# A change to a kernel

A Trainium2 kernel in Tile. Each change is traced through the code before it is run; then its result is given, and at the end why.

## The inputs

From the reference program:

~~~python
D_MODEL = 1024
BATCH = 1
SEQ = 256
DEPTH = 2
GRID_W = 64
CTX_LEN = 256
N_MIXERS = 2
RET_HEADS = 4
RET_QK_DIM = D_MODEL // RET_HEADS
RET_V_DIM = 2 * D_MODEL // RET_HEADS
RET_CHUNK = 128
NAT_HEAD_DIM = 32
NAT_HEADS = D_MODEL // NAT_HEAD_DIM
NAT_WIN_ROWS = 8
NAT_WIN_COLS = 16
MLP_HIDDEN = 4 * D_MODEL
ROPE_BASE = 10000.0
LN_EPS = 1e-5
DN_ALPHA = (2.0 * DEPTH) ** 0.25
DN_BETA = (8.0 * DEPTH) ** -0.25
N_RET_LAYERS = (DEPTH + 1) // 2
N_NAT_LAYERS = DEPTH // 2
kernel_name = 'hybrid_retention_natten_dit'
_drawn_inputs = setup_inputs
def setup_inputs(seed: int = 0) -> dict:
    key = jax.random.key(seed)
    ks = jax.random.split(key, 17)
    f32 = jnp.float32
    def nrm(k, shape, scale):
        return jax.random.normal(k, shape, f32) * scale
    qk_w = RET_HEADS * RET_QK_DIM
    v_w = RET_HEADS * RET_V_DIM
    base_decay = jnp.log(-jnp.log(1.0 - 2.0 ** (-5.0 - jnp.arange(RET_HEADS, dtype=f32))))
    return {
        'x': nrm(ks[0], (BATCH, SEQ, D_MODEL), 1.0),
        'c': nrm(ks[1], (BATCH, D_MODEL), 1.0),
        'ctx': nrm(ks[2], (BATCH, CTX_LEN, D_MODEL), 1.0),
        'c_ctx': nrm(ks[3], (D_MODEL,), 1.0),
        'ada_w': nrm(ks[4], (DEPTH, D_MODEL, 6 * D_MODEL), 0.5 * D_MODEL ** -0.5),
        'ada_b': nrm(ks[5], (DEPTH, 6 * D_MODEL), 0.02),
        'ret_w_in': nrm(ks[6], (N_RET_LAYERS, D_MODEL, 2 * qk_w + 2 * v_w), D_MODEL ** -0.5),
        'ret_w_o': nrm(ks[7], (N_RET_LAYERS, v_w, D_MODEL), DN_BETA * v_w ** -0.5),
        'ret_decay': base_decay + nrm(ks[8], (N_RET_LAYERS, 2, RET_HEADS), 0.1),
        'nat_w_in': nrm(ks[9], (N_NAT_LAYERS, D_MODEL, 3 * D_MODEL), D_MODEL ** -0.5),
        'nat_w_o': nrm(ks[10], (N_NAT_LAYERS, D_MODEL, D_MODEL), DN_BETA * D_MODEL ** -0.5),
        'nat_rpb': nrm(ks[11], (N_NAT_LAYERS, NAT_HEADS, 2 * NAT_WIN_ROWS - 1, 2 * NAT_WIN_COLS - 1), 0.1),
        'mlp_w1': nrm(ks[12], (DEPTH, D_MODEL, MLP_HIDDEN), D_MODEL ** -0.5),
        'mlp_w2': nrm(ks[13], (DEPTH, MLP_HIDDEN, D_MODEL), DN_BETA * MLP_HIDDEN ** -0.5),
        'ln_g': 1.0 + nrm(ks[14], (DEPTH, 2, D_MODEL), 0.02),
        'ln_b': nrm(ks[15], (DEPTH, 2, D_MODEL), 0.02),
    }
def setup_inputs(seed=0):
    import zlib
    import numpy as np
    out = dict(_drawn_inputs(seed))
    spreads = {}
    factors = {'ada_b': 3.274, 'nat_rpb': 64.0}
    for name, (base, spread) in spreads.items():
        noise = np.random.default_rng([zlib.crc32(name.encode()), seed]).standard_normal(out[name].shape)
        drawn = base * np.exp(spread * noise) if base else spread * noise
        out[name] = jnp.asarray(drawn.astype(out[name].dtype))
    for name, factor in factors.items():
        out[name] = (out[name] * factor).astype(out[name].dtype)
    return out
~~~

## The kernel

This version passes the check below. Parts that the changes do not touch are left out, as marked.

~~~python
import math
from contextlib import ExitStack
import numpy as np
import concourse.bass as bass
import concourse.tile as tile
from concourse import mybir
from concourse._compat import with_exitstack
F32 = mybir.dt.float32
F32R = mybir.dt.float32r
AF = mybir.ActivationFunctionType
ALU = mybir.AluOpType
PSUM = bass.MemoryType.PSUM
DRAM = bass.MemoryType.DRAM
P = 128
D = 1024
KC = D // P
NT = 512
NLAT = 256
GRID_W = 64
RH = 4
DK = 256
DV = 512
NH = 32
HD = 32
HID = 4096
EPS = 1e-5
ALPHA = (2.0 * 2) ** 0.25
BIG = 1.0e30
CONST_COLS = {}
LINE = 16
def make_consts():
    f = np.float32
    parts = []
    def add(name, a):
        off = sum(p.shape[1] for p in parts)
        CONST_COLS[name] = (off, a.shape[1])
# ... lines 37 to 47 stand in the diff
            sel4[32 * j + i, i] = 1.0
    add("sel4", sel4)
    inv = f(1.0) / (f(10000.0) ** (np.arange(0, 128, 2, dtype=f) / f(128.0)))
    row = np.arange(NLAT // GRID_W).astype(f)
    col = np.arange(GRID_W).astype(f)
    inv2 = inv[p % 64]
    for nm, ax in (("row", row), ("col", col)):
        ang = (ax[None, :] * inv2[:, None]).astype(f)
# ... lines 56 to 61 stand in the diff
CONSTS, DIST = make_consts()
class InOrder:
    def __init__(self, tc, engine, on):
        self.tc, self.engine, self.on = tc, engine, on
    def __getattr__(self, name):
        f = getattr(self.engine, name)
        def call(*args, **kwargs):
            r = f(*args, **kwargs)
            return self.tc.keep_in_program_order(r) if self.on else r
        return call
class Rows:
    def __init__(self, tiles):
        self.tiles = tiles
    def __getitem__(self, at):
        p, k, cols = at
        return self.tiles[k][p, cols]
PIN = {"sync"}
@with_exitstack
def kernel_body(
    ctx: ExitStack,
    tc: tile.TileContext,
    x,
    c,
    ctx_in,
    c_ctx,
    ada_w,
    ada_b,
    ret_w_in,
    ret_w_o,
    ret_decay,
    nat_w_in,
    nat_w_o,
    nat_rpb,
    mlp_w1,
    mlp_w2,
    ln_g,
    ln_b,
    consts,
    dist,
    out,
):
    nc = tc.nc
    pe, act, dve, pool, sp = (
        InOrder(tc, getattr(nc, e), e in PIN)
        for e in ("tensor", "scalar", "vector", "gpsimd", "sync")
    )
    ec = ctx.enter_context
    WB = 5
    smp = ec(tc.tile_pool(name="smp", bufs=4))
    cpool = ec(tc.tile_pool(name="cpool", bufs=1))
    rawp = ec(tc.tile_pool(name="rawp", bufs=4))
    hip = ec(tc.tile_pool(name="hip", bufs=WB))
    lop = ec(tc.tile_pool(name="lop", bufs=WB))
    scp = ec(tc.tile_pool(name="scp", bufs=8))
    arena = ec(tc.tile_pool(name="arena", bufs=1))
    dram = ec(tc.tile_pool(name="dram", bufs=1, space=DRAM))
    psp = ec(tc.tile_pool(name="psp", bufs=8, space=PSUM))
    def small(pool_, n, tag, **kw):
        return pool_.tile([P, -(-n // LINE) * LINE], F32, tag=tag, **kw)[:, :n]
    uid = [0]
    def nm(s):
        uid[0] += 1
        return f"{s}_{uid[0]}"
    def bank(s="ps"):
        return psp.tile([P, 512], F32, tag="ps", name=nm(s))
    def slot(i, shape, dt, s):
        return arena.tile(shape, dt, tag=f"s{i}", name=nm(s))
    def scr(s, dt=F32):
        return scp.tile([P, 512], dt, tag="scr", name=nm(s))
# ... lines 131 to 141 left out
    def w_rows(wt, r0, nr, c0, ncol):
        specs.append((wt[r0 : r0 + nr, c0 : c0 + ncol], nr // P, ncol))
    WI, WO = ret_w_in[0], ret_w_o[0]
    for h in range(RH):
# ... lines 146 to 148 left out
        for u in range(2):
            w_rows(WI, 512 * u, 512, D + h * DK, DK)
        if h:
            for u in range(4):
                w_rows(WI, 256 * u, 256, 2 * D + h * DV, DV)
        for u in range(4):
            w_rows(WI, 256 * u, 256, 4 * D + h * DV, DV)
# ... lines 156 to 163 left out
            spec_w1(0, hf * 2048 + fp * 256)
        for half in range(2):
            for u in range(8):
                w_rows(mlp_w2[0], hf * 2048 + u * 256, 256, half * 512, 512)
    NW, NWO = nat_w_in[0], nat_w_o[0]
    def spec_nq(base, gp):
        for u in range(2):
            w_rows(NW, 512 * u, 512, base + gp * 256, 256)
    def spec_nv(half):
        for u in range(4):
            w_rows(NW, 256 * u, 256, 2 * D + half * 512, 512)
    for kind, i in (
        ("q", 0), ("k", 0), ("q", 1), ("v", 0), ("k", 1), ("k", 2), ("q", 2), ("v", 1), ("q", 3), ("k", 3)
    ):
        if kind == "v":
            spec_nv(i)
        else:
            spec_nq(D if kind == "k" else 0, i)
    for us_ in ((0, 1), (2, 3)):
        for half in range(2):
            for u in us_:
                w_rows(NWO, u * 256, 256, half * 512, 512)
    for fp in range(16):
        spec_w1(1, fp * 256)
    def spec_w2(u, half):
        w_rows(mlp_w2[1], u * 256, 256, half * 512, 512)
    scratch_units = set()
    for u in range(16):
        for half in range(2):
            if (u, half) == (10, 0):
                scratch_units.add(len(specs))
                spec_w2(13, 0)
            if (u, half) != (13, 0):
                spec_w2(u, half)
    units = []
    taken = [0]
    pending = []
    def fetch(n, in_scratch=False, at=None):
        for src, k, ncol in specs[len(units) : len(units) + max(n, 0)]:
            raw = rawp.tile([P, k, ncol], F32, tag="raw", name=nm("raw"))
            sp.dma_start(out=raw[:], in_=src.rearrange("(k p) n -> p k n", p=P))
            if in_scratch or len(units) in scratch_units:
                hi, lo = Rows([scr("hi", F32R) for _ in range(k)]), Rows([scr("lo", F32R) for _ in range(k)])
                for i in range(k):
                    act.copy(out=hi[:, i, :], in_=raw[:, i, :])
                    pending.append((lo[:, i, :], raw[:, i, :], hi[:, i, :]))
                units.append((hi, lo))
                continue
            if at is None:
                hi = hip.tile([P, k, ncol], F32R, tag="hi", name=nm("hi"))
                lo = lop.tile([P, k, ncol], F32R, tag="lo", name=nm("lo"))
            else:
                both = slot(at, [P, 2, k, ncol], F32R, "hilo")
                hi, lo = both[:, 0], both[:, 1]
            act.copy(out=hi[:], in_=raw[:])
            pending.append((lo[:], raw[:], hi[:]))
            units.append((hi, lo))
    def lows(n=100):
        for lo, raw, hi in pending[:n]:
            dve.tensor_sub(out=lo, in0=raw, in1=hi.bitcast(F32))
        del pending[:n]
    def take(n, ahead=WB, open_=0):
        first = taken[0]
        while len(units) < min(first + max(n, ahead), len(specs)):
            fetch(1)
            lows()
# ... lines 230 to 236 stand in the diff
    brow0 = scr("brow0")[:, :P]
    sp.dma_start(out=crow[0:8, :], in_=c.rearrange("a (k p) -> (a k) p", p=P))
    act.dma_start(out=crow[8:16, :], in_=c_ctx.rearrange("(k p) -> k p", p=P))
    act.dma_start(out=cst0[:], in_=consts[:, 0:NC0])
    act.dma_start(out=brow0[0:16, :], in_=ada_b[0][0 : 2 * D].rearrange("(r p) -> r p", p=P))
    def cv(name, p0=0, p1=P):
        o, w = CONST_COLS[name]
        if o < NC0:
            return cst0[p0:p1, o : o + w]
        return cst1[p0:p1, o - NC0 : o - NC0 + w]
    ident = cv("ident")
    lnT = cpool.tile([P, 2, 2, 2, KC], F32, tag="lnT", name="lnT")
# ... lines 249 to 254 stand in the diff
        pe.transpose(pc[:, 0:16], crow[0:16, :], ident[0:16, 0:16])
        act.activation(out=scol[:].rearrange("p a k -> p (a k)"), in_=pc[:, 0:16], func=AF.Silu)
        for t in range(2):
            dve.tensor_copy(
                out=cT[:, :, :, t], in_=scol[:, t, :].unsqueeze(2).broadcast_to([P, KC, 16])
            )
    def first_biases():
        pc = bank("pc")
        pe.transpose(pc[:, 0:16], brow0[0:16, :], ident[0:16, 0:16])
        for a in range(2):
            dve.tensor_scalar_add(out=bcol[:, a], in0=pc[:, 8 * a : 8 * a + 8], scalar1=float(a))
    def ln_rows():
# ... lines 267 to 277 stand in the diff
    misc = cpool.tile([P, 40], F32, tag="misc", name="misc")
    mhalf, onecol, lgm = misc[:, 0:1], misc[:, 1:34], misc[:, 36:40]
    dve.memset(mhalf[:], -0.5)
    lgn = cpool.tile([P, 2, 8], F32, tag="lgn", name="lgn")
    mods = {}
    for l in range(2):
        for w in range(2):
            mods[l, w] = cpool.tile([P, 2, KC, 2], F32, tag=f"mod{l}{w}", name=f"mod{l}{w}")
    RR = [cpool.tile([P, 2, D], F32, tag=f"R{t}", name=f"R{t}") for t in range(2)]
    R = [RR[t // 2][:, t % 2, :] for t in range(4)]
    NRR = 7
    HALFW = GRID_W // 2
    rpb_rows = dram.tile([64, NH, 2, NRR, HALFW], F32, tag="rpbr", name="rpb_rows")
    rpb_in = nat_rpb[0]
    rpb_neg = dram.tile([NH, 15, 31], F32, tag="rpbn", name="rpb_neg")
    def outside():
        neg = scr("neg")
        act.dma_start(out=neg[:NH, :465], in_=rpb_in.rearrange("h r c -> h (r c)"))
        pool.tensor_scalar_mul(out=neg[:NH, :465], in0=neg[:NH, :465], scalar1=-1.0)
        act.dma_start(out=rpb_neg[:].rearrange("h r c -> h (r c)"), in_=neg[:NH, :465])
        far = scr("far")
        pool.memset(far[:], BIG)
        dst = rpb_rows[:].rearrange("q (a h) b d c -> (q a) (h b d c)", a=2)
        for i in range(NH * NRR * GRID_W // 1024):
            sp.dma_start(out=dst[:, 512 * i : 512 * i + 512], in_=far[:])
    def shifted_biases(q):
        cs = min(max(q - 8, 0), GRID_W - 16)
        for b in range(2):
            c0, c1 = max(cs, HALFW * b), min(cs + 16, HALFW * (b + 1))
            if c0 < c1:
                src = rpb_neg[:, 4 : 4 + NRR, 15 - q + c0 : 15 - q + c1]
                sp.dma_start(out=rpb_rows[q][:, b, :, c0 - HALFW * b : c1 - HALFW * b], in_=src)
    pool.memset(onecol[:], 0.0)
    pool.memset(onecol[:, 1:2], 1.0)
    grow = {}
    for l in range(2):
        for w in range(2):
            grow[l, w] = dram.tile([2, D], F32, tag=f"grow{l}{w}", name=f"grow{l}{w}")
    def ada_load(l, k, offs):
        raw = rawp.tile([P, 2, 512], F32, tag="raw", name=nm("rawa"))
        w_ap = ada_w[l]
        sp.dma_start(
            out=raw[:],
            in_=bass.AP(
                w_ap.tensor,
                w_ap.offset + k * P * 6 * D + offs[0],
                [[6 * D, P], [offs[1] - offs[0], 2], [1, 512]],
            ),
# ... lines 326 to 332 stand in the diff
                out=brow[64 * i : 64 * i + 64, :nb],
                in_=bass.AP(ab.tensor, ab.offset + offs[i], [[nb, 2], [0, 32], [1, nb]]),
            )
        return brow
    def ada_mm(pr, k, nb, rhs):
        lhsT = cT[:, k, :, :].rearrange("p a t -> p (a t)")
        for j in range(4):
            pe.matmul(
                pr[32 * j : 32 * j + 32, 0:nb],
                lhsT=lhsT,
                rhs=rhs(j),
                start=(k == 0),
                stop=(k == KC - 1),
                tile_position=(0, 32 * j),
            )
    def ada_row(pr, brow, nb, p0=0, p1=P, row=None):
        if row is None:
# ... lines 350 to 370 stand in the diff
        if l == 1 or w == 0:
            return ada_load(l, n, offs)
        raw = rawp.tile([P, 2, 512], F32, tag="raw", name=nm("rawa"))
        w_ap = ada_w[l][256 * (n % 4) : 256 * (n % 4) + 256, offs[n // 4] : offs[n // 4] + 512]
        sp.dma_start(out=raw[:], in_=w_ap.rearrange("(k p) n -> p k n", p=P))
        return raw
    def weigh(acc, raw, t, k, first):
        col = scol[:, t, k : k + 1]
        if first:
# ... lines 380 to 396 stand in the diff
            due.pop(0)()
    def bg_stream():
        plan = []
        for l, w, part in (
            [(0, 0, 2), (0, 1, 0), (0, 1, 1), (0, 1, 2)]
            + [(1, 0, 0), (1, 0, 1), (1, 0, 2), (1, 1, 0), (1, 1, 1), (1, 1, 2)]
        ):
            sh, sc, g = 3 * w * D, (3 * w + 1) * D, (3 * w + 2) * D
            offs = (sh + 512 * part, sc + 512 * part) if part < 2 else (g, g + 512)
            for n in range(KC):
                plan.append((l, w, part, offs, n))
        nxt = bg_load(*plan[0])
        yield
        for step, (l, w, part, offs, n) in enumerate(plan):
            raw = nxt
# ... lines 412 to 436 stand in the diff
                for t in range(nt):
                    dve.on = n == 0 and (w, part) == (0, 0)
# ... lines 439 to 455 stand in the diff
    bg_max = [39]
    def bg(n=1):
        for _ in range(n):
            if bg_done[0] < bg_max[0]:
                flush()
                bg_done[0] += 1
                next(bgs, None)
    def bg_until(n):
        while bg_done[0] < n:
            bg()
    def load_gate(l, w, nt=2, eng=nc.scalar):
        G = cpool.tile([P, 2, D], F32, tag="G", name=nm("G"))
        gt = grow[l, w]
        for t in range(nt):
            eng.dma_start(out=G[:, t, :], in_=gt[t : t + 1, :].broadcast_to([P, D]))
        return G
    hTh = cpool.tile([P, KC, NT], F32R, tag="hTh", name="hTh")
    hTl = cpool.tile([P, KC, NT], F32R, tag="hTl", name="hTl")
    def hs(k, a, b):
        return hTh[:, k, a:b], hTl[:, k, a:b]
    def mod_pt(src, half):
        pt = bank("pt")
        for i in range(4):
            pe.transpose(pt[:, tsl(i)], src[:, tsl(4 * half + i)], ident)
        return pt
    def mod_aff(pt, half, t, A, B, on_act=None, halves=False):
        tmp = scr("aff")
        for i in range(4):
            k = 4 * half + i
            a, b = A[:, k, t // 2 : t // 2 + 1], B[:, k, t // 2 : t // 2 + 1]
            o, x_ = tmp[:, tsl(i)], pt[:, tsl(i)]
            if halves:
                o = o.rearrange("p (b r c) -> p b r c", b=2, r=2)
                x_ = x_.rearrange("p (r b c) -> p b r c", b=2, r=2)
            if not (half if on_act is None else on_act):
                dve.tensor_scalar(out=o, in0=x_, scalar1=a, scalar2=b, op0=ALU.mult, op1=ALU.add)
            else:
                act.activation(out=o, in_=x_, func=AF.Identity, scale=a, bias=b)
        return tmp
    def mod_split(tmp, half, t, eng, halves=False):
        ks = slice(4 * half, 4 * half + 4)
        if halves:
            hi, lo = (
                h[:, ks, :NLAT].rearrange("p k (b r) -> p k b r", b=2)[:, :, :, 64 * t : 64 * t + 64]
                for h in (hTh, hTl)
            )
            split(tmp[:].rearrange("p (k b r) -> p k b r", k=4, b=2), hi, lo, eng)
            return
        split(tmp[:].rearrange("p (k t) -> p k t", k=4), hTh[:, ks, tsl(t)], hTl[:, ks, tsl(t)], eng)
    def modulate(src, t, A, B):
        pts = [mod_pt(src, half) for half in range(2)]
        for half in range(2):
            tmp = mod_aff(pts[half], half, t, A, B)
            mod_split(tmp, half, t, pool if t % 2 == 0 else dve)
    def fold(l_ln, i_ln, l, w):
        flush()
        AB = smp.tile([P, 2, KC, 2], F32, tag="AB", name=nm("AB"), bufs=1)
        m = mods[l, w]
        g = lnT[:, 0, l_ln, i_ln, :].unsqueeze(2).broadcast_to([P, KC, 2])
        b = lnT[:, 1, l_ln, i_ln, :].unsqueeze(2).broadcast_to([P, KC, 2])
        pool.tensor_mul(out=AB[:, 0], in0=m[:, 1], in1=g)
        pool.tensor_mul(out=AB[:, 1], in0=m[:, 1], in1=b)
        pool.tensor_add(out=AB[:, 1], in0=AB[:, 1], in1=m[:, 0])
        return AB[:, 0], AB[:, 1]
    def ln_tiles(gb, l, i, scaled=True):
        for a in range(2):
            if scaled:
                r = ((a * 2 + l) * 2 + i) * KC
                src = lns[r : r + KC, :].rearrange("(o k) p -> o (k p)", o=1)
            else:
                src = (ln_g, ln_b)[a][l, i : i + 1, :]
            sp.dma_start(out=gb[:, a, :], in_=src.broadcast_to([P, D]))
    def rstd_of(mv, eng=pool):
        r = smp.tile([P, 1], F32, tag="rstd", name=nm("rstd"))
# ... lines 530 to 533 left out
    def stat(t, half):
        if half == 0:
            stats[t] = smp.tile([P, 2, 6], F32, tag="st", name=nm("st"))
        dve.bn_stats(out=stats[t][:, half, :], in_=R[t][:, half * 512 : (half + 1) * 512])
    def moments(t):
        mv = smp.tile([P, 2], F32, tag="mv", name=nm("mv"))
        dve.bn_aggr(out=mv[:], in_=stats[t][:])
        return mv, rstd_of(mv, dve)
    def shift_of(mv, r):
        nmr = smp.tile([P, 1], F32, tag="nmr", name=nm("nmr"))
# ... lines 544 to 547 left out
    def normalize(t, xn):
        mv, r = moments(t)
        act.activation(out=xn, in_=R[t], func=AF.Identity, scale=r[:], bias=shift_of(mv, r)[:])
    def center(t, half, mv, r, xn, shift=None):
# ... lines 552 to 557 left out
        else:
            act.activation(out=xn[:, sl], in_=R[t][:, sl], func=AF.Identity, scale=r[:], bias=shift[:])
# ... lines 560 to 568 left out
    def gated(ps, t, half, G):
        tmp = scr("acc")
        dve.tensor_mul(out=tmp[:], in0=ps[:], in1=G[:, t // 2, half * 512 : (half + 1) * 512])
        return tmp
    def add_to(t, half, tmp, eng):
        sl = slice(half * 512, (half + 1) * 512)
        eng.tensor_add(out=R[t][:, sl], in0=R[t][:, sl], in1=tmp[:])
# ... lines 576 to 578 left out
    pq = [bank("pq") for _ in range(2)]
    AQ = (S_GS, S_SH, S_SL, S_VH)
    adas, ws = {}, {}
    def chunk_ada(k):
        raw = slot(AQ[k], [P, 2, KC, P], F32, "rawq")
        for i in range(2):
            w_ap = ada_w[0][:, i * D + P * k : i * D + P * k + P]
            sp.dma_start(out=raw[:, i], in_=w_ap.rearrange("(k p) n -> p k n", p=P))
        adas[k] = lambda i, kk: raw[:, i, kk, :]
    def pair_ada(k):
        raws = []
        for kh in range(2):
            raw = slot(AQ[k % 4 + kh], [P, 2, 4, 2 * P], F32, "rawq")
            for i in range(2):
                w_ap = ada_w[0][512 * kh : 512 * kh + 512, i * D + P * k : i * D + P * k + 2 * P]
                sp.dma_start(out=raw[:, i], in_=w_ap.rearrange("(k p) n -> p k n", p=P))
            raws.append(raw)
        for j in range(2):
            adas[k + j] = lambda i, kk, j=j: raws[kk // 4][:, i, kk % 4, tsl(j)]
    def chunk_x(k, n=1):
        cols = slice(P * k, P * (k + n))
        for a, src in enumerate((x, ctx_in)):
            sp.dma_start(out=RR[a][:, :, cols], in_=src[0][:, cols].rearrange("(t p) c -> p t c", p=P))
    class Weights:
        Q, V = slice(0, DK), slice(DK, DK + DV)
        def __init__(self, k):
            self.raw = rawp.tile([P, DK + DV], F32, tag="raw", name=nm("raw"))
            for cols, c0 in ((self.Q, 0), (self.V, 2 * D)):
                n = cols.stop - cols.start
                sp.dma_start(out=self.raw[:, cols], in_=WI[P * k : P * k + P, c0 : c0 + n])
        def high(self, cols=slice(0, DK + DV)):
            if cols.start == 0:
                self.hi = hip.tile([P, DK + DV], F32R, tag="hi", name=nm("hi"))
            act.copy(out=self.hi[:, cols], in_=self.raw[:, cols])
        def low(self, cols=slice(0, DK + DV)):
            if cols.start == 0:
                self.lo = lop.tile([P, DK + DV], F32R, tag="lo", name=nm("lo"))
# ... lines 616 to 625 left out
    still = scr("still", F32R)
# ... lines 627 to 633 left out
    def spare(t):
        return strips[t][:, 1536:2048]
    def strip_tables(dt):
        act.activation(out=lgn[:, 0], in_=lgn[:, 0], func=AF.Exp)
        pool.tensor_scalar_mul(out=lgn[:, 0], in0=lgn[:, 0], scalar1=-1.0)
        pool.tensor_scalar(
            out=lgn[:, 1], in0=lgn[:, 0], scalar1=256.0, scalar2=-math.log(16.0), op0=ALU.mult, op1=ALU.add
# ... lines 641 to 648 left out
    def make_strip(h, lgn, lgm, dt):
        e = [scr("e")[:, :384] for _ in range(4)]
# ... lines 651 to 653 left out
        act.activation(out=e[2], in_=dt[:, 0], func=AF.Exp, scale=lf, bias=lgn[:, 1, h : h + 1])
        act.activation(
            out=e[3], in_=dt[:, 0], func=AF.Exp, scale=lgm[:, h : h + 1], bias=lgn[:, 1, 4 + h : 5 + h]
# ... lines 657 to 662 left out
    prs, pts, rows = {}, {}, {}
    def chunk_sums(k, i):
        if k not in prs:
            prs[k] = bank("pada")
        for kk in range(KC):
            j = kk % 4
            pe.matmul(
# ... lines 670 to 674 left out
                tile_position=(0, 32 * j),
            )
    def chunk_row(k, cols=slice(0, 2 * P)):
        if cols.start == 0:
            rows[k] = smp.tile([P, 256], F32, tag="row", name=nm("row"), bufs=1)
        dve.tensor_copy(out=rows[k][:, cols], in_=prs[k][:, cols])
    def chunk_columns(k):
        for i in range(2):
            pe.matmul(
                prs[k][:, 2 * i : 2 * i + 2], lhsT=rows[k][:, tsl(i)], rhs=cv("sel4")[:, 0:2],
                start=True, stop=True,
            )
        dve.tensor_add(
            out=mods[0, 0][:, :, k, :],
            in0=prs[k][:, 0:4].rearrange("p (s t) -> p s t", s=2),
            in1=bcol[:, :, k].unsqueeze(2).broadcast_to([P, 2, 2]),
        )
    KINDS = slice(0, NLAT), slice(NLAT, NT)
    def chunk_turn(k):
        pts[k] = bank("pt")[:, 0:256], prs[k][:, 256:512]
        for t in range(4):
            pe.transpose(pts[k][t // 2][:, tsl(t % 2)], R[t][:, tsl(k)], ident)
    def modulated(e, out_ap, pt, k, a):
        sc, sh = mods[0, 0][:, 1, k, a : a + 1], mods[0, 0][:, 0, k, a : a + 1]
        if e is act:
            act.activation(out=out_ap, in_=pt, func=AF.Identity, scale=sc, bias=sh)
        else:
            dve.tensor_scalar(out=out_ap, in0=pt, scalar1=sc, scalar2=sh, op0=ALU.mult, op1=ALU.add)
    def chunk_modulate(k, between=lambda: None):
        tmp = scr("aff")
# ... lines 705 to 707 left out
        for e, a in ((act, 1), (dve, 0)):
            modulated(e, tmp[:, KINDS[a]], pts[k][a], k, a)
        dve.tensor_sub(out=hTl[:, k, :], in0=tmp[:], in1=hTh[:, k, :].bitcast(F32))
# ... lines 711 to 731 left out
    act.dma_start(
        out=lgn[:, 0], in_=ret_decay[0].rearrange("(o d) h -> o (d h)", o=1).broadcast_to([P, 8])
# ... lines 734 to 753 left out
    pv = [bank("pv") for _ in range(4)]
# ... lines 755 to 757 left out
    for k in range(KC):
        if k == 0:
            dt = slot(S_VL, [P, 4, 384], F32, "dt")
            sp.dma_start(out=dt[:, 0], in_=dist)
        if k == 3:
            sp.dma_start(out=cst1[:], in_=consts[:, NC0:])
# ... lines 764 to 768 left out
        elif k:
# ... lines 770 to 800 left out
    pe.on = sp.on = False
    cosr = cv("cosrow").unsqueeze(2).broadcast_to([P, 4, 64])
    cosc = cv("coscol").unsqueeze(1).broadcast_to([P, 4, 64])
    def sin_ap(dc, p0, p1):
        if dc == 0:
            return cv("sinrow", p0, p1).unsqueeze(2).broadcast_to([64, 4, 64])
        return cv("sincol", p0, p1).unsqueeze(1).broadcast_to([64, 4, 64])
    def rotate(pb, th, tl, keep=False):
        for dc in range(2):
            ps = pb[dc]
            lat = ps[:, :NLAT].rearrange("p (r c) -> p r c", r=4)
            t12 = scr("t12")
# ... lines 813 to 823 left out
    def proj_T(th, tl, first=False):
        pb = [bank("pq") for _ in range(2)]
# ... lines 826 to 842 left out
    for h in range(RH):
# ... lines 844 to 858 left out
        else:
# ... lines 860 to 865 left out
            pv = [bank("pv") for _ in range(4)]
# ... lines 867 to 878 left out
        def gates(ts, between=()):
            pgs = [bank("pg") for _ in ts]
# ... lines 881 to 890 left out
        def gate(t):
            return gates((t,))[0]
        def masked_scores():
# ... lines 894 to 897 left out
            for sc in range(4):
                w = NT if sc >= 2 else NLAT
                pS = bank("pS")
# ... lines 901 to 909 left out
                tmp = scr("sm")
                if sc >= 2:
                    dve.tensor_mul(
                        out=tmp[:].rearrange("p (a t) -> p a t", a=2),
# ... lines 914 to 916 left out
                else:
                    dve.tensor_mul(out=tmp[:, :w], in0=pS[:, :w], in1=strip(h)[:, 1, off : off + 256])
                split(tmp[:, :w], hi[:, o : o + w], lo[:, o : o + w])
                res.append((hi[:, o : o + w], lo[:, o : o + w]))
                o += w
            return res
        if h == 0:
            pg = gate(0)
# ... lines 925 to 928 left out
            pg = gate(1)
            act.activation(out=gs[:, 1, :], in_=pg[:], func=AF.Silu)
        else:
            S = masked_scores()
            for t in range(2):
                pg = gate(t)
# ... lines 935 to 937 left out
        for t in range(4):
            po = bank("po")
            scs = list(range(4)) if t < 2 else [2, 3]
            for i, sc in enumerate(scs):
                a, b = S[sc]
                mm3(po[:], (a[:, tsl(t)], b[:, tsl(t)]), (vh[:, sc, :], vl[:, sc, :]), i == 0, i == len(scs) - 1)
            bs = smp.tile([P, 6], F32, tag="st", name=nm("bs"))
            dve.bn_stats(out=bs[:], in_=po[:])
            mv = smp.tile([P, 2], F32, tag="mv", name=nm("mv"))
            dve.bn_aggr(out=mv[:], in_=bs[:])
            r = rstd_of(mv)
            on = scr("on")[:] if t < 2 else gs[:, t, :]
# ... lines 950 to 956 left out
        def to_oT(t):
            pT = bank("pT")
            for i in range(4):
                pe.transpose(pT[:, tsl(i)], gs[:, t, tsl(i)], ident)
# ... lines 961 to 964 left out
        for t, pg in zip((2, 3), gates((2, 3), between)):
            sg = scr("sg")
# ... lines 967 to 972 left out
        def tok_mm(t, half, us):
            pw = bank("pw")
# ... lines 975 to 980 left out
        if not last:
            for half in range(2):
                us = take(2)
                for t in range(4):
# ... lines 985 to 987 left out
                    elif t % 2 == 1:
                        bg()
        else:
# ... lines 991 to 993 left out
            gb = slot(S_VL, [P, 2, D], F32, "gb")
            ln_tiles(gb, 0, 0)
            A, B = fold(0, 0, 0, 1)
            xns = []
            for i in range(2):
                xn2 = slot((S_VH, S_GS)[i], [P, 2, D], F32, "xn")
# ... lines 1000 to 1002 left out
            def white(t, mv, r):
                act.activation(out=xns[t], in_=R[t], func=AF.Identity, scale=r[:], bias=shift_of(mv, r)[:])
# ... lines 1005 to 1020 left out
            tmp = proj(1, 1)
            p0 = turn(0)
            add_to(1, 1, tmp, dve)
# ... lines 1024 to 1031 left out
            tmp = proj(2, 1)
            p1 = turn(1)
            add_to(2, 1, tmp, dve)
# ... lines 1035 to 1047 left out
    def relu_sq(ps, sl, hh, hl):
        w = sl.stop - sl.start
        r = scr("r")
# ... lines 1051 to 1066 left out
    for hf in range(2):
# ... lines 1068 to 1073 left out
        if hf == 0:
            us = take(2, 2)
            pbs = [[bank("p1") for _ in range(2)] for _ in range(2)]
# ... lines 1077 to 1101 left out
        for fp in range(len(hid), 8):
            ht = hslot(fp)
            pb = [bank("p1") for _ in range(2)]
# ... lines 1105 to 1111 left out
            hid.append(ht)
# ... lines 1113 to 1119 left out
        for half in range(2):
            last = hf == 1 and half == 1
            pb = [bank("p2") for _ in range(4)]
# ... lines 1123 to 1137 left out
            if not last:
                for t in range(4):
                    accumulate(pb[t], t, half, G2)
                continue
            bg_until(87)
            held = take(4)
            gb = slot(S_VL, [P, 2, D], F32, "gb")
            ln_tiles(gb, 0, 1)
            xns = []
            for i in range(2):
                xn2 = slot(HS[i], [P, 2, D], F32, "xn")
# ... lines 1149 to 1168 left out
            A, B = fold(0, 1, 1, 0)
# ... lines 1170 to 1196 left out
    QS = -float(HD) ** -0.5
# ... lines 1198 to 1205 left out
    def q_mm(p, u):
        if u == 0:
            qus[p] = take(2, 0), [bank("pn") for _ in range(2)]
# ... lines 1209 to 1217 left out
    def q_evac(p):
        for i, pb in enumerate(qus[p][1]):
# ... lines 1220 to 1230 left out
    def k_mm(g, a=0, b=NT):
# ... lines 1232 to 1234 left out
        pb = bank("pn")
# ... lines 1236 to 1252 left out
    def v_part(half, t):
        if t == 0:
            vu[0] = take(4, 0)
        ps = bank("pnv")
# ... lines 1257 to 1282 left out
    def scores(n):
        g, qt = n // 2, n % 2
        pss[n] = [bank("pqk") for _ in range(4)]
        q, k = q_of(g), kTs[g // 2][:, g % 2]
        for i, (a, b) in enumerate(((0, 0), (0, 1), (1, 0))):
            for j in range(4):
                js = slice(32 * j, 32 * j + 32)
                pe.matmul(
                    pss[n][j][:], lhsT=q[js, a, tsl(qt)], rhs=k[js, b, :], start=(i == 0), stop=(i == 2),
                    tile_position=(32 * j, 0),
                )
    def soften(n):
        mn = smp.tile([P, 4], F32, tag="mn", name=nm("mn"), bufs=3)
        sm = sums[n] = smp.tile([P, 4], F32, tag="sums", name=nm("sums"), bufs=3)
        for j in range(4):
            s = Es[n, j] = scr("s")
            dve.tensor_tensor_reduce(
# ... lines 1300 to 1304 left out
                op0=ALU.add,
# ... lines 1306 to 1308 left out
            act.activation(
                out=s[:], in_=s[:], func=AF.Exp, scale=-1.0, bias=mn[:, j : j + 1], accum_out=sm[:, j : j + 1]
# ... lines 1311 to 1314 left out
    def invert(n):
        rr = rrs[n] = smp.tile([P, 4, HD], F32, tag="rr", name=nm("rr"), bufs=1)
        dve.reciprocal(out=sums[n][:], in_=sums[n][:])
        dve.tensor_copy(out=rr[:], in_=sums[n][:].unsqueeze(2).broadcast_to([P, 4, HD]))
# ... lines 1319 to 1322 left out
    def gather(n):
        o = 0 if n % 2 else P
        c0 = 24 if n % 2 else 0
        for j in range(4):
            pool.tensor_copy(
                out=pt_at(n, RAW)[:, 32 * j : 32 * j + 32].rearrange("p (r c) -> p r c", r=4),
                in_=Es[n, j][:, o : o + P].rearrange("p (r c) -> p r c", r=4)[:, :, c0 : c0 + 8],
# ... lines 1330 to 1332 left out
    def flip(n, sums_too=True):
        for j in range(4):
            pp = bank("ppt")
            for i, kc in enumerate((n % 2, 2, 3)):
                pe.transpose(pp[:, tsl(i)], Es[n, j][:, tsl(kc)], ident)
            w = 3 * P
            if j == 3:
                pe.transpose(pp[:, tsl(3)], pt_at(n, RAW), ident)
# ... lines 1341 to 1346 left out
    def flip_sums(n):
        pe.transpose(av_half(n)[:, P:], rrs[n][:].rearrange("p h d -> p (h d)"), ident)
    oTs = [None]
    rts = {}
    def turned(n):
        rts[n] = smp.tile([P, P], F32, tag="rt", name=nm("rt"), bufs=2)
        act.copy(out=rts[n][:], in_=av_half(n)[:, P:])
    def attend(n):
# ... lines 1355 to 1358 left out
        for i, kc in enumerate((qt, 2, 3)):
            for j in range(4):
                pe.matmul(
# ... lines 1362 to 1366 left out
                    tile_position=(0, 32 * j),
# ... lines 1368 to 1378 left out
    def rest_mm(half):
        pr = bank("pnv")
        sels = scr("sel")
        for qt in range(2):
            sel = sels[:, 32 * qt : 32 * qt + 32]
            pool.tensor_copy(
                out=sel.rearrange("p (r c) -> p r c", r=4),
                in_=ident.rearrange("p (r c) -> p r c", r=4)[:, :, 24 * qt : 24 * qt + 8],
            )
            v = vtile(1 - qt, half).rearrange("p (g j d) -> p j g d", g=4, j=4)
            for j in range(4):
                pe.matmul(
                    pr[32 * j : 32 * j + 32, tsl(qt)], lhsT=sel, rhs=v[:, j], start=True, stop=True,
                    tile_position=(0, 32 * j),
                )
        return pr
    def rest_evac(pr):
        for j in range(4):
            js = slice(32 * j, 32 * j + 32)
            for dst, g0, ng, qt in (
                (ring[1][js, 512:1024], 0, 4, 0),
                (turns[0][js, 14 * P :], 0, 2, 1),
                (turns[1][js, 14 * P :], 2, 2, 1),
            ):
                (dve.tensor_copy if qt else act.copy)(
                    out=dst.rearrange("p (g j d) -> p g j d", g=ng, j=4)[:, :, j],
                    in_=pr[js, tsl(qt)].rearrange("p (g d) -> p g d", g=4)[:, g0 : g0 + ng],
# ... lines 1406 to 1416 left out
    def wo_first(half, t, parts=(slice(0, 512),)):
        if t == 0:
            wous[half] = take(2, 0)
        for cols in parts:
            wops[half, t] = wops[half, t, cols.start] = bank("pnw")
# ... lines 1422 to 1451 left out
    ring[0] = slot(N_B, [P, 2048], F32, "bias")
    G1 = cpool.tile([P, 2, D], F32, tag="G", name=nm("G"))
    ring[1] = G1[:, 1, :]
    act.dma_start(out=G1[:, 0, :], in_=grow[1, 0][0:1, :].broadcast_to([P, D]))
# ... lines 1456 to 1464 left out
    av[0] = bank("pav")
# ... lines 1466 to 1500 left out
    W01 = lambda: wo_first(0, 1), lambda: t01.append(gated(wops[0, 1], 1, 0, G1))
# ... lines 1502 to 1520 left out
    for n, (early, late, last, before, after) in enumerate(STEPS):
# ... lines 1522 to 1559 left out
    xn2 = slot(N_K0, [P, 2, D], F32, "xn")
    gb = slot(N_K1, [P, 2, D], F32, "gb")
    ln_tiles(gb, 1, 0)
    A, B = fold(1, 0, 1, 1)
    x0, x1 = xn2[:, 0, :], xn2[:, 1, :]
    st1 = small(smp, 24, "st1", name="st1", bufs=1).rearrange("p (q s) -> p q s", q=4)
    def wo_last(t, half, cols=slice(0, 512)):
        ps = wops[half, t, cols.start] if half else bank("pnw")
# ... lines 1568 to 1573 left out
    def settle_quarter(q, ps):
        sl, c = slice(256 * q, 256 * q + 256), slice(256 * (q % 2), 256 * (q % 2) + 256)
        tmp = scr("acc")
        dve.tensor_mul(out=tmp[:, :256], in0=ps[:, c], in1=G1[:, 0, sl])
        dve.tensor_add(out=R[1][:, sl], in0=R[1][:, sl], in1=tmp[:, :256])
# ... lines 1579 to 1582 left out
    ps = bank("pnw")
# ... lines 1584 to 1611 left out
    def direct(pts, t):
        hi, lo = hTh[:, :, toks(t)], hTl[:, :, toks(t)]
        tmps = [scr("aff") for _ in range(2)]
        def part(on_act, half, out_of):
            for i in range(4):
# ... lines 1617 to 1619 left out
                if on_act:
                    act.activation(out=o, in_=x_, func=AF.Identity, scale=a, bias=b)
                else:
                    dve.tensor_scalar(out=o, in0=x_, scalar1=a, scalar2=b, op0=ALU.mult, op1=ALU.add)
        for half in range(2):
            part(half == 0, half, lambda k, i: hi[:, k])
        def low(half):
            part(half == 1, half, lambda k, i: tmps[half][:, tsl(i)])
# ... lines 1628 to 1641 left out
    def activate(ps):
        r = scr("r")[:, :256]
# ... lines 1644 to 1646 left out
    def turn_block(r, t, f2, ht=ht):
        pt = bank("pt")
        for i in range(2):
            pe.transpose(pt[:, tsl(i)], r[:, tsl(i)], ident)
        src = pt[:, :256].rearrange("p (i t) -> p i t", i=2)
        hi, lo = (ht[:, 2 * f2 : 2 * f2 + 2, a, tsl(t)] for a in range(2))
        act.copy(out=hi, in_=src)
        dve.tensor_sub(out=lo, in0=src, in1=hi.bitcast(F32))
# ... lines 1655 to 1667 left out
    p00, p01 = [bank("p1t") for _ in range(2)]
# ... lines 1669 to 1687 left out
    p10, p11 = [bank("p1t") for _ in range(2)]
# ... lines 1689 to 1712 left out
    for f4 in range(1, 8):
        ht = slot(HS1[f4], [P, 4, 2, NLAT], F32R, "hid1")
        for f2 in range(2):
            us = take(2)
            pb = [bank("p1") for _ in range(2)]
# ... lines 1718 to 1725 left out
        hid.append(ht)
# ... lines 1727 to 1730 left out
    parts = {(t, half): [(bank("p2"), FULL)] for t, half in ((0, 0), (0, 1), (1, 0))}
    parts[1, 1] = [(bank("p2"), slice(256 * q, 256 * q + 256)) for q in range(2)]
    def mm2b(t, half, u, un, only=None):
        wh, wl = un
        for i, (ps, cols) in enumerate(parts[t, half]):
# ... lines 1736 to 1746 left out
    for u in range(13):
# ... lines 1748 to 1753 left out
        if u == 6:
            gb = slot(HS1[0], [P, 2, D], F32, "gb")
# ... lines 1756 to 1759 left out
    st1 = scr("st1")[:, :24].rearrange("p (q s) -> p q s", q=4)
# ... lines 1761 to 1764 left out
    def settle_quarter(q):
        ps = parts[1, q // 2][q % 2][0][:, quarter(q % 2)]
        tmp = scr("acc")
        dve.tensor_mul(out=tmp[:, :256], in0=ps, in1=G2[:, 0, quarter(q)])
        dve.tensor_add(out=R[1][:, quarter(q)], in0=R[1][:, quarter(q)], in1=tmp[:, :256])
# ... lines 1770 to 1772 left out
    def last_norm(t, a, half, mv, r):
        sl = slice(512 * half, 512 * half + 512)
        xn = xn2[:, t, sl]
        dve.scalar_tensor_tensor(
# ... lines 1777 to 1781 left out
            op1=ALU.add if a else ALU.mult,
        )
        if a:
            (sp, act)[half].dma_start(out=out[0, tsl(t), sl], in_=xn)
# ... lines 1786 to 1793 left out
    for half in range(2):
# ... lines 1795 to 1798 left out
        sp.dma_start(out=out[0, tsl(0), sl], in_=xn)
# ... lines 1800 to 1813 left out
_INS = [
    "x", "c", "ctx", "c_ctx", "ada_w", "ada_b", "ret_w_in", "ret_w_o", "ret_decay",
# ... lines 1816 to 1818 left out
def kernel(**inputs):
# ... lines 1820 to 1828 left out
    for name, a in named:
        arrays[f"in_{name}_dram"] = a
        args.append(nc.dram_tensor(f"in_{name}_dram", a.shape, _mybir.dt.from_np(a.dtype), kind="ExternalInput").ap())
    for i, (shape, dtype) in enumerate(_OUTS):
        dt = _mybir.dt.from_np(_np.dtype(dtype))
        args.append(nc.dram_tensor(f"out_{i}_dram", shape, dt, kind="ExternalOutput").ap())
# ... lines 1835 to 1838 left out
~~~

## The check

Each version is built for the chip and then run in the instruction-level simulator with its race detector on. The run must end, and the outputs must be finite and agree with the reference within bounds. A version can fail by a data race, a semaphore race, a deadlock, NaN or inf, wrong values, a read of memory that it has not written, or a refusal by the build. The simulator fills memory that was never written with NaN and refuses most reads of bytes that still belong to an earlier tile. Tile gives a tile its slot at its first write; tiles of one tag take their slots in the order in which the code first writes them, while other ready work may be reordered; a deadlock over slots is found when the kernel is built.

## Change 1, to the kernel above

~~~diff
--- before.py
+++ after.py
@@ -37,11 +37,6 @@
         parts.append(a.astype(f))
     p = np.arange(P)
     add("ident", np.eye(P))
-    sel = np.zeros((P, 8))
-    for j in range(4):
-        for i in range(2):
-            sel[32 * j + i, 2 * j + i] = 1.0
-    add("sel", sel)
     sel4 = np.zeros((P, 4))
     for j in range(4):
         for i in range(2):
@@ -56,6 +51,7 @@
         add("cos" + nm, np.cos(ang))
         sg = np.where(p < 64, 1.0, -1.0)[:, None]
         add("sin" + nm, np.sin(ang) * sg)
+    add("fold", p[:, None] % 32 == np.arange(32)[None, :])
     base = np.concatenate(parts, axis=1)
     d = (np.arange(384)[None, :] - 128 - p[:, None]).astype(f)
     return np.ascontiguousarray(base, dtype=f), np.ascontiguousarray(d)
@@ -230,7 +226,7 @@
         taken[0] = first + n
         assert len(units) - len(pending) >= first + n - open_
         return units[first : first + n]
-    NC0 = P + 8 + 4
+    NC0 = P + 4
     cst0 = cpool.tile([P, NC0], F32, tag="cst0", name="cst0")
     cst1 = cpool.tile([P, CONSTS.shape[1] - NC0], F32, tag="cst1", name="cst1")
     crow = scr("crow")[:, :P]
@@ -249,6 +245,8 @@
     cT = cpool.tile([P, KC, 16, 2], F32, tag="cT", name="cT")
     scol = cpool.tile([P, 2, KC], F32, tag="scol", name="scol")
     bcol = cpool.tile([P, 2, KC], F32, tag="bcol", name="bcol")
+    acol = cpool.tile([P, 3, 2, KC], F32, tag="acol", name="acol")
+    COLUMNS = (0, 1), (1, 0), (1, 1)
     lns = dram.tile([64, P], F32, tag="lns", name="lns")
     def first_columns():
         pc = bank("pc")
@@ -267,11 +265,19 @@
         rows = scr("rows")[:, :P]
         sp.dma_start(out=rows[0:32, :], in_=ln_g.rearrange("l i (k p) -> (l i k) p", p=P))
         sp.dma_start(out=rows[32:64, :], in_=ln_b.rearrange("l i (k p) -> (l i k) p", p=P))
+        for i, (l, w) in enumerate(COLUMNS):
+            sp.dma_start(
+                out=rows[64 + 16 * i : 80 + 16 * i, :],
+                in_=ada_b[l][3 * w * D : (3 * w + 2) * D].rearrange("(r p) -> r p", p=P),
+            )
         return rows
     def ln_columns(rows):
         pc = bank("pc")
-        pe.transpose(pc[:, 0:64], rows[0:64, :], ident[0:64, 0:64])
+        pe.transpose(pc[:, 0:112], rows[0:112, :], ident[0:112, 0:112])
         dve.tensor_copy(out=lnT[:].rearrange("p a b c k -> p (a b c k)"), in_=pc[:, 0:64])
+        ab = pc[:, 64:112].rearrange("p (i s k) -> p i s k", i=3, s=2)
+        for a in range(2):
+            dve.tensor_scalar_add(out=acol[:, :, a], in0=ab[:, :, a], scalar1=float(a))
         lsc = scr("lsc")
         pool.tensor_scalar_mul(out=lsc[0:64, :P], in0=rows[0:64, :], scalar1=ALPHA)
         pool.dma_start(out=lns[:], in_=lsc[0:64, :P])
@@ -326,7 +332,7 @@
         )
         return raw
     def ada_bias(l, offs, nb):
-        brow = smp.tile([P, 256], F32, tag="brow", name=nm("brow"), bufs=1)
+        brow = scr("brow")
         ab = ada_b[l]
         for i in range(2):
             sp.dma_start(
@@ -350,21 +356,46 @@
             row = smp.tile([P, 256], F32, tag="row", name=nm("row"), bufs=1)
         dve.tensor_add(out=row[p0:p1, :nb], in0=pr[p0:p1, 0:nb], in1=brow[p0:p1, :nb])
         return row
-    def ada_columns(l, w, pr, row, nb, c0):
-        ni = nb // P
-        for i in range(ni):
+    def folded(red, acc, t, c0, n):
+        dve.tensor_reduce(
+            out=red[:, t, c0 // 32 : (c0 + n) // 32], in_=acc.rearrange("p (b i) -> p b i", i=32),
+            axis=mybir.AxisListType.X, op=ALU.add, apply_transpose=True,
+        )
+    def ada_columns(l, w, red, c0):
+        pr = bank("pada")
+        for j in range(4):
             pe.matmul(
-                pr[:, 256 + 8 * i : 264 + 8 * i],
-                lhsT=row[:, i * P : (i + 1) * P],
-                rhs=cv("sel"),
+                pr[32 * j : 32 * j + 32, 0:16],
+                lhsT=cv("fold"),
+                rhs=red[:].rearrange("p t (k j) -> p j (t k)", j=4)[:, j],
                 start=True,
                 stop=True,
-            )
-        m = mods[l, w]
-        for s in range(2):
-            src = pr[:, 256 : 256 + 8 * ni].rearrange("p (i s j t) -> p s j i t", i=ni, s=2, j=2)[:, s]
-            dst = m[:, s, c0 : c0 + 2 * ni, :].rearrange("p (j i) t -> p j i t", i=ni)
-            dve.tensor_scalar_add(out=dst, in0=src, scalar1=float(s))
+                tile_position=(0, 32 * j),
+            )
+        dve.tensor_add(
+            out=mods[l, w][:, :, c0 : c0 + 4, :],
+            in0=pr[:, 0:16].rearrange("p (t s k) -> p s k t", t=2, s=2),
+            in1=acol[:, COLUMNS.index((l, w)), :, c0 : c0 + 4].unsqueeze(3).broadcast_to([P, 2, 4, 2]),
+        )
+    def ada_gate(l, w, red, nt):
+        tmp = scr("gate")[0:32, :]
+        bias, tot, row = tmp[:, 0:32], tmp[:, 64 : 64 + 32 * nt], tmp[:, 128 : 128 + 32 * nt]
+        g = (3 * w + 2) * D
+        pool.dma_start(out=bias, in_=ada_b[l][g : g + D].rearrange("(b i) -> b i", i=32))
+        pr = bank("pada")
+        pe.matmul(
+            pr[0:32, 0 : 32 * nt], lhsT=cv("fold"), rhs=red[:, :nt].rearrange("p t b -> p (t b)"),
+            start=True, stop=True, tile_position=(0, 0),
+        )
+        dve.transpose(out=tot, in_=pr[0:32, 0 : 32 * nt])
+        dve.tensor_add(
+            out=row.rearrange("p (t i) -> p t i", t=nt), in0=tot.rearrange("p (t i) -> p t i", t=nt),
+            in1=bias.unsqueeze(1).broadcast_to([32, nt, 32]),
+        )
+        for t in range(nt):
+            pool.dma_start(
+                out=grow[l, w][t].rearrange("(b i) -> b i", i=32), in_=row[:, 32 * t : 32 * t + 32]
+            )
     def on_pe(l, w, part):
         return (l, w, part) == (0, 0, 2)
     def bg_load(l, w, part, offs, n):
@@ -380,17 +411,6 @@
             dve.tensor_scalar_mul(out=acc, in0=raw, scalar1=col)
         else:
             dve.scalar_tensor_tensor(out=acc, in0=raw, scalar=col, in1=acc, op0=ALU.mult, op1=ALU.add)
-    def fold_rows(pr, js, nt, src):
-        for t in range(nt):
-            for i, j in enumerate(js):
-                pe.matmul(
-                    pr[32 * j : 32 * j + 32, 0:256],
-                    lhsT=onecol[:, 1 - t : 33 - t],
-                    rhs=src(t)[:, i * 256 : (i + 1) * 256],
-                    start=(t == 0),
-                    stop=(t == nt - 1),
-                    tile_position=(0, 32 * j),
-                )
     due = []
     def flush():
         while due:
@@ -412,25 +432,30 @@
             if step + 1 < len(plan):
                 nxt = bg_load(*plan[step + 1])
             nt = 2 if l == 0 or (w == 0 and part < 2) else 1
-            if n == 0:
-                brow = ada_bias(l, offs, 256)
-                row = None
             if on_pe(l, w, part):
                 if n == 0:
                     pr = bank("pada")
+                if n == KC - 2:
+                    brow = ada_bias(l, offs, 256)
                 ada_mm(pr, n, 256, lambda j: raw[:, j // 2, (j % 2) * 256 : (j % 2 + 1) * 256])
                 if n == KC - 1:
                     row = ada_row(pr, brow, 256)
-            elif l == 0:
+                    for t in range(2):
+                        pool.dma_start(
+                            out=grow[l, w][t].rearrange("(j c) -> j c", j=4), in_=row[t:P:32, :]
+                        )
+                yield
+                continue
+            if n == 0:
+                red = smp.tile([P, 2, 32], F32, tag="red", name=nm("red"), bufs=2)
+            if l == 0:
                 for kk in range(2):
                     for t in range(nt):
                         weigh(spare(t), raw[:, kk, :], t, 2 * (n % 4) + kk, n % 4 == 0 and kk == 0)
                 if n % 4 == 3:
                     yield
-                    s = n // 4
-                    pr = bank("pada")
-                    fold_rows(pr, (2 * s, 2 * s + 1), nt, spare)
-                    row = ada_row(pr, brow, 256, 64 * s, 64 * s + 64, row)
+                    for t in range(nt):
+                        folded(red, spare(t), t, 512 * (n // 4), 512)
             else:
                 if n == 0:
                     acc = slot(S_VL, [P, 2, D], F32, "acc")
@@ -439,17 +464,13 @@
                     weigh(acc[:, t], raw[:].rearrange("p a n -> p (a n)"), t, n, n == 0)
                     dve.on = False
                 if n == KC - 1:
-                    pr = bank("pada")
-                    fold_rows(pr, range(4), nt, lambda t: acc[:, t])
-                    row = ada_row(pr, brow, 256)
+                    for t in range(nt):
+                        folded(red, acc[:, t], t, 0, D)
             if n == KC - 1:
                 if part < 2:
-                    due.append(lambda a=(l, w, pr, row, 256, 4 * part): ada_columns(*a))
+                    due.append(lambda a=(l, w, red, 4 * part): ada_columns(*a))
                 else:
-                    for t in range(2 - l):
-                        pool.dma_start(
-                            out=grow[l, w][t].rearrange("(j c) -> j c", j=4), in_=row[t:P:32, :]
-                        )
+                    due.append(lambda a=(l, w, red, 2 - l): ada_gate(*a))
             yield
     bgs = bg_stream()
     bg_done = [0]
~~~

### Trace

**Step 1. Hunks.**
- H1: removes the constant `sel` (8 columns).
- H2: adds `fold` [128, 32] after the sin/cos tables.
- H3: `NC0` goes from 140 to 132; `cst0` and `cst1` change size.
- H4: new `acol` [P, 3, 2, 8] in `cpool`, and `COLUMNS`.
- H5: `ln_rows` loads rows 64..111 from `ada_b`; the transpose widens to 112; `acol` is written from `pc[:, 64:112]`.
- H6: `brow` moves from `smp` to tag `scr`.
- H7: new `folded` (DVE transposing reduce), new `ada_columns`, new `ada_gate` (tags `ps`, `scr`, DRAM `grow`).
- H8: removes `fold_rows`.
- H9, H10: `bg_stream` allocates `red` (tag `red`, bufs 2), loads `brow` at n = 6 and defers `ada_columns` and `ada_gate` through `due`.

**Step 2. Constants.** `ident` holds columns 0..127 and `sel4` 128..131, so `NC0` = 132 ends exactly after `sel4`. The tables take 4 + 4 + 64 + 64 = 136 columns, so `fold` sits at 268..299, which is `cst1[:, 136:168]`. `cst1` is loaded at `k == 3` of the first chunk loop. The first `cv("fold")` read comes after 16 background steps, in the retention part. No printed line still names `"sel"` as a constant.

**Step 3. `acol`.** For i = 0, 1, 2 the DMAs fill rows 64..79, 80..95 and 96..111. Each source is 2·D = 2048 elements, 16 rows of 128: 8 shift rows, then 8 scale rows. `rows[0:112]` is fully written before the transpose. `pc[:, 64:112]` splits as (i = 3, s = 2, k = 8). Adding `float(a)` gives 0 for shift and 1 for scale, which replaces the removed `scalar1=float(s)`. The call site of `ln_columns` is left out. `lnT` comes from the same function and is first read at `fold(0, 0, 0, 1)`. The first `acol` read is earlier, at the flush after step 16, so its order against `ln_columns` cannot be seen in the printed lines.

**Step 4. What `folded` computes.** The Trainium skill, "VectorE: DVE Perf Modes", states that the DVE transpose works on independent 32×32 blocks, and that a reduce runs only along the free dimension. With the transpose applied to `acc` viewed as (p, b, i = 32), partition 32q + i receives column 32b + i of partitions 32q..32q+31. The reduce then gives red[32q + i, t, b] = the sum over quadrant q of acc[·, 32b + i].

`fold[p, m]` = (p % 32 == m), so the matmul adds the four quadrants. The Trainium skill does not say how `apply_transpose` combines with a reduce. The shapes agree: input [128, 16, 32] and output [128, 16] for l = 0; input [128, 32, 32] and output [128, 32] for l = 1. Both operands are fp32 in SBUF on DVE.

**Step 5. Who writes `red`.**
- l = 0, plan (0, 1, part), nt = 2: n = 3 writes b = 0..15 with c0 = 0, and n = 7 writes b = 16..31 with c0 = 512, for both t. `bg_load` takes `offs[n // 4]`, so for `part < 2` the first half is shift and the second half is scale.
- l = 1: for `part < 2` `ada_load` gives [shift 512 | scale 512], and `folded(..., 0, D)` writes all 32 b.
- (1, 1, 0) and (1, 1, 1) have nt = 1, so `red[:, 1]` is never written under that tile name.

**Step 6. Does `ada_columns` read the unwritten half?** The operand is `rhs=red[:].rearrange("p t (k j) -> p j (t k)", j=4)[:, j]`. It has 16 columns, t = 0 and t = 1, with element offset 32t + 4k + j. The merge is legal because t's step of 32 equals 8 × 4. `ada_columns(l, w, red, c0)` takes no `nt`, so for (1, 1, 0) and (1, 1, 1) the matmul reads `red[:, 1, :]`.

The removed code did not have this gap. `fold_rows` with nt = 1 used `onecol[:, 1:33]`, which wrote all 32 partitions of each quadrant, with zeros outside row 0. `row` was therefore fully defined.

**Step 7. What those bytes hold.** The `red` allocations alternate between two slots:

| Allocation | Plan entry | Slot |
|---|---|---|
| 1 | (0,1,0) | A |
| 2 | (0,1,1) | B |
| 3 | (0,1,2) | A |
| 4 | (1,0,0) | B |
| 5 | (1,0,1) | A |
| 6 | (1,0,2) | B |
| 7 | (1,1,0) | A |
| 8 | (1,1,1) | B |
| 9 | (1,1,2) | A |

Whichever slot tile 7 receives, bytes 128..255 of each partition were last written by an earlier `red` tile. In slot A that is tile 5, (1,0,1), with nt = 2. The simulator refuses most reads of bytes that still belong to an earlier tile.

The call is reached: the background stream must pass (1,1,0) and (1,1,1), because `fold(1, 0, 1, 1)` calls `flush()` and reads `mods[1, 1]`. The line `nt = 2 if l == 0 or (w == 0 and part < 2) else 1` stands as unchanged context and gives 1 for l = 1, w = 1. The first of the four matmuls, j = 0, already covers offsets 32, 36, ..., 60. This read is certain on every schedule.

**Step 8. Index check of the columns.** b = 4k' + j with k' = 0..7, where k' = 4s + k. The feature is 32b + i = 512s + 128k + 32j + i, and the output partition is 32j + i. `"p (t s k) -> p s k t"` matches `mods[:, s, c0 + k, t]`, with c0 = 4·part. The four matmuls each use `start=True`, in different quadrants of one bank, so no group clears another group's bits. The DVE add has one PSUM input and one SBUF input.

**Step 9. `ada_gate`.** The argument `2 - l` gives 2 for (0,1,2) and 1 for (1,0,2) and (1,1,2). That equals nt in each case, and the read `red[:, :nt]` stays inside written bytes.
- `pr[i, (t b)]` is transposed per 32×32 block to `tot[b, (t i)]`, which matches `bias` laid out as `(b i)`.
- `bias` uses columns 0..31, `tot` 64..127 and `row` 128..191, so the ranges are disjoint.
- Both SBUF inputs of the add start at partition 0.
- A DVE transpose sourced from PSUM is new here, and the Trainium skill lists that path only as SBUF to SBUF. A refusal by the build is possible but is not shown.

The write to `grow` is now deferred to a flush. `bg_until(87)` covers 80 steps + 6 extra yields + 1 initial = 87 resumptions. The last `due` entry is appended in resumption 87 and needs a later flush, which `fold(0, 1, 1, 0)` supplies. The `load_gate` calls are in left-out lines. A missing flush before one of them would also be a read of unwritten memory.

**Step 10. `brow` and space.** `brow` is written in columns 0..255 on partitions 0..63 and 64..127 at n = 6, and read at n = 7, so it holds one `scr` slot for a single step. `smp` loses 1 KiB and gains 2 × 256 B, `acol` adds 192 B, and the constants grow by 96 B. The net change is a small decrease. PSUM banks are now taken at the flush and released at once, which shortens their hold compared with before.

**Step 11. Weighing.** A build refusal of the transposing reduce or of the PSUM-sourced transpose would come first, but no printed line establishes one. A deadlock over `scr` or `red` slots is not shown either. The certain fault is the `ada_columns` matmul for (1,1,0), which reads `red[:, 1]` while it still holds an earlier tile's data. The forecast is a failure by that read.

Verdict before the run: it reads memory that it has not written, or goes out of bounds (chance of passing: 6 in 100).

### Result

The version read memory that it had not written, or went out of bounds.

~~~text
RuntimeError: Attempt to read data for sbuf tensor red_885_5602 (id: 713) accessed memory that's potentially conflicting with
  - red_796_5018 (line 450, id: 634)
~~~

## Trying a fix

Steps 5 to 7 found this: `red_885_5602` is the tile read, likely the one for (1, 1, 0), and `red_796_5018` from line 450 the earlier tile still owning `red[:, 1]`. A repair can define that half; `fold` reads both columns of `mods[1, 1]`, and zeros match the old rows.

~~~diff
--- before.py
+++ after.py
@@ -449,4 +449,6 @@
             if n == 0:
                 red = smp.tile([P, 2, 32], F32, tag="red", name=nm("red"), bufs=2)
+                if nt == 1 and part < 2:
+                    pool.memset(red[:, 1], 0.0)
             if l == 0:
                 for kk in range(2):
~~~

The memset covers both tiles with nt = 1 that reach `ada_columns`, so all 16 matmul columns are defined and the second column becomes the bias alone. The slot is taken at n = 0 instead of n = 7, but the tile two allocations back has been flushed by then, and space is unchanged. The remaining risk is a deferred `grow` write read too early in left-out lines, or wrong values from the transposing reduce. A pass is likely. Chance of passing: 85 in 100.

The patched version passed the check.

The run confirms that with `red[:, 1]` zeroed the columns are defined and the values agree; the patched version was not run on a chip. The patch cures the fault. Zeroing that half is one repair and not the only one: `ada_columns` could read only the counts that were written, as long as the second column of `mods[1, 1]` is written in another way before `fold` reads it. The second column is the matching entry of `acol`, which is the bias for the shift and the bias plus 1 for the scale. The patch costs one Pool memset for each of (1, 1, 0) and (1, 1, 1), and their `red` slots are taken at n = 0. It keeps the rest of the change. `ada_gate` already reads `red[:, :nt]`, so that reader needs no mending.

## Why change 1 failed

The deciding rule is the check's own: most reads of bytes that still belong to an earlier tile are refused, this matmul's included, whatever becomes of the value. Before the change, zero columns of `onecol` wrote the unused rows, so a count of 1 left nothing undefined.

On a chip (not run), the stale columns would reach only the t = 1 entries of `mods[1, 1]`. The printed `mod_aff` indexes `t // 2`, which is 0 for latent tiles, so the output would likely be unharmed. Other readers, such as the one in `direct`, are left out.

The trace in hindsight. The forecast before the first run was right, and steps 5 to 7 decided it.

The patched version keeps the transposing reduce and the PSUM-sourced `dve.transpose`. Its pass settles the build doubts of steps 9 and 11 for the build and the simulator only. It also settles there the doubts over the order of `acol` (step 3) and the flush before `load_gate` (step 9), both of which rested on left-out lines. The reading of `apply_transpose` in step 4 was an inference, and the passing values support it. The strict slot alternation in step 7 was assumed; the message neither confirms nor needs it. The trace named no second fault, and none showed.

To carry over. When a producer loop fills a tile over a variable count such as `nt`, check that every consumer reads only what was written for that count, or that whatever else it reads is written first. In a rotating tag the unwritten part can still belong to an earlier tile.
